# A change to a kernel

A Trainium2 kernel in Tile. Each change is traced through the code before it is run; then its result is given, and at the end why.

## The inputs

From the reference program:

~~~python
D_MODEL = 2048
BATCH = 1
SEQ = 256
DEPTH = 2
HEAD_DIM = 128
D_MIX = D_MODEL
N_HEADS_A = 10
N_HEADS_B = 6
N_HEADS_C = 8
N_HEADS_D = 8
IDX_HEADS = 16
IDX_DIM = 64
TOPK_MAX = 256
DILATED = ((128, 1), (512, 4), (2048, 16))
BLOCK = 128
ROPE_THETA = 10000.0
EPS = 1e-6
A_Q = N_HEADS_A * HEAD_DIM
IDX_Q = IDX_HEADS * IDX_DIM
B_W = N_HEADS_B * HEAD_DIM
C_W = N_HEADS_C * HEAD_DIM
D_W = N_HEADS_D * HEAD_DIM
SPLIT0 = (A_Q, HEAD_DIM, HEAD_DIM, IDX_Q, IDX_DIM, IDX_HEADS, B_W, B_W, B_W, D_MIX)
SPLIT1 = (C_W, C_W, C_W, D_W, D_W, D_W, N_HEADS_D, D_MIX)
IN0 = sum(SPLIT0)
IN1 = sum(SPLIT1)
kernel_name = 'hybrid_dsa_dilated_stickbreak_fox'
F32 = jnp.float32
_drawn_inputs = setup_inputs
def setup_inputs(seed: int = 0) -> dict:
    key = jax.random.key(seed)
    ks = jax.random.split(key, 10)
    nrm = jax.random.normal
    return {
        'x': nrm(ks[0], (BATCH, SEQ, D_MODEL), F32),
        'norm0': 1.0 + 0.02 * nrm(ks[1], (D_MODEL,), F32),
        'w_in0': nrm(ks[2], (D_MODEL, IN0), F32) * D_MODEL ** -0.5,
        'w_out0': nrm(ks[3], (D_MIX, D_MODEL), F32) * D_MIX ** -0.5,
        'norm1': 1.0 + 0.02 * nrm(ks[4], (D_MODEL,), F32),
        'w_in1': nrm(ks[5], (D_MODEL, IN1), F32) * D_MODEL ** -0.5,
        'b_f1': 2.0 + 0.5 * nrm(ks[6], (N_HEADS_D,), F32),
        'w_out1': nrm(ks[7], (D_MIX, D_MODEL), F32) * D_MIX ** -0.5,
        'norm_f': 1.0 + 0.02 * nrm(ks[8], (D_MODEL,), F32),
    }
def setup_inputs(seed=0):
    import zlib
    import numpy as np
    out = dict(_drawn_inputs(seed))
    spreads = {}
    factors = {'norm0': 3.924, 'norm1': 5.709, 'norm_f': 2.864}
    for name, (base, spread) in spreads.items():
        noise = np.random.default_rng([zlib.crc32(name.encode()), seed]).standard_normal(out[name].shape)
        drawn = base * np.exp(spread * noise) if base else spread * noise
        out[name] = __import__('jax').numpy.asarray(drawn.astype(out[name].dtype))
    for name, factor in factors.items():
        out[name] = (out[name] * factor).astype(out[name].dtype)
    return out
~~~

## The kernel

This version passes the check below.

~~~python
import numpy as np
import concourse.bass as bass
import concourse.tile as tile
from concourse import mybir
from concourse._compat import with_exitstack
F32 = mybir.dt.float32
BF16 = mybir.dt.bfloat16
F32R = mybir.dt.float32r
AF = mybir.ActivationFunctionType
OP = mybir.AluOpType
PSUM = bass.MemoryType.PSUM
P = 128
NT = 2
SEQ = 256
D = 2048
KT = D // P
HD = 128
HA, HB, HC, HDD = 10, 6, 8, 8
NI, DI = 16, 64
TOPK = 64
EPS = 1e-6
BIG = 1.0e30
O0 = np.cumsum([0, HA * HD, HD, HD, NI * DI, DI, NI, HB * HD, HB * HD, HB * HD]).tolist()
O1 = np.cumsum([0, HC * HD, HC * HD, HC * HD, HDD * HD, HDD * HD, HDD * HD, HDD]).tolist()
ORDER0 = ["B0", "K", "I0", "I1", "B1", "B2", "B3", "A0", "A2", "A4", "A6", "A8", "B4", "B5"]
ORDER1 = ["C0", "F1", "G1"] + [f"C{h}" for h in range(2, HC)] + [f"D{h}" for h in range(HDD)]
YPOS = {}
for _n in ORDER0:
    if _n[0] in "AB":
        for _j in range(2 if _n[0] == "A" else 1):
            YPOS[f"{_n[0]}{int(_n[1]) + _j}"] = len(YPOS)
def _inter(base, dim):
    half = dim // 2
    r = np.empty(dim, np.int64)
    r[0::2] = base + np.arange(half)
    r[1::2] = base + half + np.arange(half)
    return r
def _run_of(base, h):
    return np.arange(base + h * HD, base + (h + 1) * HD)
def _cols0(n):
    qa, ka, va, iq, ik, iw, qb, kb, vb, g = O0
    h = int(n[1:] or 0)
    if n == "K":
        p = [_inter(ka, HD), _run_of(va, 0), _inter(ik, DI), np.arange(iw, iw + NI)]
    elif n[0] == "I":
        p = [_inter(iq + (8 * h + i) * DI, DI) for i in range(8)]
    elif n[0] == "B":
        p = [_inter(qb + h * HD, HD), _inter(kb + h * HD, HD), _run_of(vb, h), _run_of(g, HA + h)]
    else:
        p = [_inter(qa + h * HD, HD), _inter(qa + (h + 1) * HD, HD), _run_of(g, h), _run_of(g, h + 1)]
    return np.concatenate(p)
def _cols1(n):
    qc, kc, vc, qd, kd, vd, fl, g = O1
    h = int(n[1:])
    if n[0] == "F":
        p = [_run_of(qc, h), _run_of(kc, h), np.arange(fl, fl + HDD)]
    elif n[0] == "G":
        p = [_run_of(vc, h), _run_of(g, h)]
    elif n[0] == "C":
        p = [_run_of(qc, h), _run_of(kc, h), _run_of(vc, h), _run_of(g, h)]
    else:
        p = [_run_of(qd, h), _run_of(kd, h), _run_of(vd, h), _run_of(g, HC + h)]
    return np.concatenate(p)
FIRST = (1, 1, 2, 2, 2, 2, 2, 2, 2)
REST = (4, 4, 4, 4)
def _plan(widths, first):
    out, off = [], 0
    for i, w in enumerate(widths):
        pc, kt = [], 0
        for n in (FIRST if (first and i == 0) else REST):
            pc.append((off, kt, n))
            off += P * n * w
            kt += n
        out.append((w, pc))
    return out
def _tile_w(w, cols, plan):
    parts = []
    for c, (_, pc) in zip(cols, plan):
        wc = w[:, c]
        for _, kt, n in pc:
            parts.append(wc[kt * P:(kt + n) * P].reshape(n, P, -1).transpose(1, 0, 2).reshape(-1))
    return np.ascontiguousarray(np.concatenate(parts))
C0 = [_cols0(n) for n in ORDER0]
C1 = [_cols1(n) for n in ORDER1]
CO = [np.arange(i * 512, (i + 1) * 512) for i in range(4)]
PL0 = _plan([len(c) for c in C0], True)
PL1 = _plan([len(c) for c in C1], False)
PLO = _plan([512] * 4, False)
ROWS0 = np.concatenate([_run_of(0, int(n[1]) + (HA if n[0] == "B" else 0)) for n in YPOS])
CW = 1792
RW = 1280
def _consts():
    q = np.arange(P)[:, None]
    k = np.arange(P)[None, :]
    f = np.float32
    tri = (q <= k).astype(f)
    one = np.ones((P, P), f)
    ntri = -(q >= k).astype(f)
    caus = np.where(k <= q, 0.0, BIG).astype(f)
    nmask = np.concatenate([caus, np.zeros((P, P), f), caus], 1)
    def dil(d):
        c = (d >= 0) & (d <= 128)
        c = c.astype(np.int64) + ((d >= 0) & (d % 4 == 0)) + ((d >= 0) & (d % 16 == 0))
        return np.where(c > 0, -np.log(np.maximum(c, 1).astype(np.float64)), BIG).astype(f)
    bmask = np.concatenate([dil(q - k), dil(q + P - np.arange(SEQ)[None, :])], 1)
    sm = np.where(q < k, 0.0, -BIG).astype(f)
    smask = np.concatenate([sm, sm, np.zeros((P, P), f)], 1)
    return np.ascontiguousarray(np.concatenate([np.eye(P, dtype=f), tri, one, ntri, -one, nmask, bmask, smask], 1))
def _rope():
    f = np.float32
    pos = np.arange(SEQ).astype(f)
    def tab(dim):
        half = dim // 2
        inv = (f(10000.0) ** (-np.arange(half, dtype=f) / f(half))).astype(f)
        ang = pos[:, None] * inv[None, :]
        c, s = np.cos(ang).astype(f), np.sin(ang).astype(f)
        return np.repeat(c, 2, 1), np.stack([-s, s], -1).reshape(SEQ, dim)
    c, s = tab(HD)
    sc = f(-(HD ** -0.5))
    t = np.concatenate([c * sc, c, s * sc, s], 1).astype(f)
    ci, si = tab(DI)
    t = np.concatenate([t, ci, si], 1)
    return np.ascontiguousarray(t.reshape(NT, P, -1).transpose(1, 0, 2).reshape(P, -1))
@with_exitstack
def trunk(ctx, tc, x, xT, g1, w0, wo0, w1, wo1, bf, gf, consts, rope, out):
    nc = tc.nc
    cp = ctx.enter_context(tc.tile_pool(name="cp", bufs=1))
    wp = ctx.enter_context(tc.tile_pool(name="wp", bufs=3))
    hp = ctx.enter_context(tc.tile_pool(name="hp", bufs=2))
    dr = ctx.enter_context(tc.tile_pool(name="dr", bufs=1, space=bass.MemoryType.DRAM))
    pj = ctx.enter_context(tc.tile_pool(name="pj", bufs=2, space=PSUM))
    pa = ctx.enter_context(tc.tile_pool(name="pa", bufs=2, space=PSUM))
    ctx.enter_context(tc.manual_schedule())
    cons = cp.tile([P, CW], F32, name="cons")
    rt = cp.tile([P, NT, RW // 2], F32, name="rt")
    xs = cp.tile([P, NT, D], F32, name="xs")
    x0 = hp.tile([P, KT + SEQ], F32, name="x0", tag="u2", bufs=1)
    g0 = x0[:, 0:KT]
    gn1 = cp.tile([P, KT], F32, name="gn1")
    bfs = cp.tile([P, HDD], F32, name="bfs")
    ident = cons[:, 0:128]
    tri1 = cons[:, 128:384]
    tri = cons[:, 128:256]
    ones = cons[:, 256:384]
    ntri = cons[:, 384:512]
    nones = cons[:, 512:640]
    nmask = cons[:, 640:1024]
    bmask = cons[:, 1024:1408]
    smask = cons[:, 1408:1792]
    xh = cp.tile([P, KT, SEQ], F32R, name="xh")
    xl = cp.tile([P, KT, SEQ], F32R, name="xl")
    yh = cp.tile([P, KT, SEQ], F32R, name="yh")
    yl = cp.tile([P, KT, SEQ], F32R, name="yl")
    ss = cp.tile([P, 3, NT, 5], F32, name="ss")
    rstd = cp.tile([P, 3, NT], F32, name="rstd")
    mhalf = cp.tile([P, NT], F32, name="mhalf")
    nc.vector.memset(ss, 0.0)
    one1 = cp.tile([P, 1], F32, name="one1")
    hr0 = cp.tile([P, NT], F32, name="hr0")
    rr = cp.tile([P, 2, NT], F32, name="rr")
    nr1 = cp.tile([P, NT], F32, name="nr1")
    vA = hp.tile([P, NT, P], F32, name="vA", tag="vt", bufs=1)
    kA = cp.tile([P, SEQ], F32, name="kA")
    ikh = cp.tile([P, 2, SEQ], F32R, name="ikh")
    ikl = cp.tile([P, 2, SEQ], F32R, name="ikl")
    iw = cp.tile([P, NT, NI], F32, name="iw")
    score = cp.tile([P, 384], F32, name="score")
    nbA = score
    logf = cp.tile([P, NT, HDD], F32, name="logf")
    cq = cp.tile([P, NT, HDD], F32, name="cq")
    cT = cp.tile([HDD, SEQ], F32, name="cT")
    cTd = dr.tile([HDD, SEQ], F32, name="cTd")
    r0, r1, r2 = rstd[:, 0, :], rstd[:, 1, :], rstd[:, 2, :]
    BLK = ((0, slice(0, P)), (1, slice(P, 384)))
    jobs = [(w0, PL0[i], n, 0) for i, n in enumerate(ORDER0)]
    jobs += [(wo0, PLO[i], f"P{i}", 1) for i in range(4)]
    jobs += [(w1, PL1[i], n, 0) for i, n in enumerate(ORDER1)]
    jobs += [(wo1, PLO[i], f"Q{i}", 1) for i in range(4)]
    pieces, halves = [], []
    for ji, (wd, (w, pc), _, _) in enumerate(jobs):
        for off, kt0, n in pc:
            for j0 in range(0, n, 2):
                halves.append((ji, len(pieces), kt0 + j0, j0, min(2, n - j0)))
            pieces.append((wd, off, n, w))
    raws, parts = {}, {}
    st = {"load": 0, "split": 0}
    def load():
        i = st["load"]
        if i == len(pieces):
            return
        st["load"] += 1
        wd, off, n, w = pieces[i]
        if i < len(FIRST):
            load_xT(sum(FIRST[:i]))
        if n == 1:
            raws[i] = hp.tile([P, n * w], F32, name="raw", tag="rl")
        else:
            raws[i] = wp.tile([P, n * w], F32, name="raw", tag="raw")
        nc.sync.dma_start(raws[i], wd[off:off + P * n * w].rearrange("(p f) -> p f", p=P))
        if i == len(FIRST):
            nc.sync.dma_start(rt.rearrange("p a b -> p (a b)"), rope)
        if i == len(FIRST) + 1:
            nc.sync.dma_start(cons, consts)
    def split(upto):
        while st["split"] < min(upto, len(halves)):
            i = st["split"]
            st["split"] += 1
            ji, pi, kt, j0, m = halves[i]
            w = pieces[pi][3]
            if jobs[ji][2] == "Q3" and kt < 8:
                hi = xh.rearrange("p a b -> p (a b)")[:, kt * w:(kt + m) * w]
                lo = xl.rearrange("p a b -> p (a b)")[:, kt * w:(kt + m) * w]
            else:
                hi = wp.tile([P, m * w], F32R, name="whi", tag="whi", bufs=4)
                lo = wp.tile([P, m * w], F32R, name="wlo", tag="wlo", bufs=4)
            if ji == 0:
                feed0(kt, m)
            rw = raws[pi][:, j0 * w:(j0 + m) * w]
            nc.scalar.activation(hi, rw, AF.Copy)
            nc.vector.tensor_tensor(lo, rw, hi.bitcast(F32), op=OP.subtract)
            parts[i] = (hi, lo)
            if i + 1 == len(halves) or halves[i + 1][1] != pi:
                load()
    side = []
    clock = {"t": 0.0}
    def start(g):
        n = next(g, None)
        if n is not None:
            side.append([g, n])
    def advance(by):
        for e in list(side):
            e[1] -= by
            if e[1] <= 0:
                try:
                    e[1] = next(e[0])
                except StopIteration:
                    side.remove(e)
    def tick(w):
        clock["t"] += w / 512
        if clock["t"] >= 0.99:
            clock["t"] -= 1.0
            advance(1)
    AHEAD = 3
    hidx = [0]
    def product(o, a, b, wh, wl, kt):
        nc.tensor.matmul(o, a, wh, start=(kt == 0), stop=False)
        nc.tensor.matmul(o, a, wl, start=False, stop=False)
        nc.tensor.matmul(o, b, wh, start=False, stop=(kt == KT - 1))
    def project(ji):
        _, (w, _), name, which = jobs[ji]
        ah, al = (yh, yl) if which else (xh, xl)
        ps = [pj.tile([P, 512], F32, name=f"pj{th}", tag=f"pj{th}") for th in range(NT)]
        mine = [i for i in range(hidx[0], len(halves)) if halves[i][0] == ji]
        hidx[0] = mine[-1] + 1
        def kts(i, ths, cs=slice(0, w)):
            _, _, kt0, _, m = halves[i]
            hi, lo = parts[i]
            for j in range(m):
                kt = kt0 + j
                for th in ths:
                    t = slice(th * P, (th + 1) * P)
                    product(ps[th][:, cs], ah[:, kt, t], al[:, kt, t], hi[:, j * w:(j + 1) * w][:, cs],
                            lo[:, j * w:(j + 1) * w][:, cs], kt)
                tick(w * len(ths) / 2)
        if name == "Q3":
            for i in mine:
                split(i + 1 + AHEAD)
                kts(i, (0,))
            finish(ps, 0)
            for c2 in range(2):
                if c2:
                    ps[1] = pj.tile([P, 512], F32, name="pj1", tag="pj1")
                for i in mine:
                    kts(i, (1,), slice(c2 * 256, (c2 + 1) * 256))
                tail(ps, c2)
            finish(ps, 1)
            return ps
        for i in mine:
            split(i + 1 + AHEAD)
            kts(i, (0, 1))
        return ps
    def rotate(dst, src, cos, sin, r, m):
        n = r * m
        t1 = hp.tile([P, 512], F32, name="rot1", tag="rt1")
        t2 = hp.tile([P, 512], F32, name="rot2", tag="rt2")
        pair = lambda a: a.rearrange("p (r m two) -> p r m two", r=r, two=2)
        wide = lambda a: a.rearrange("p (r m) -> p r m", r=r)
        cb = cos.unsqueeze(1).to_broadcast([P, r, m]) if r > 1 else wide(cos)
        sb = sin.rearrange("p (m two) -> p m two", two=2).unsqueeze(1)
        sb = sb.to_broadcast([P, r, m // 2, 2]) if r > 1 else pair(sin)
        nc.vector.tensor_tensor(wide(t1[:, 0:n]), wide(src), cb, op=OP.mult)
        nc.vector.tensor_tensor(pair(t2[:, 0:n]), pair(src)[:, :, :, ::-1], sb, op=OP.mult)
        nc.gpsimd.tensor_tensor(dst, t1[:, 0:n], t2[:, 0:n], op=OP.add)
    def turn(srcs):
        pt = pa.tile([P, 512], F32, name="tp", tag="tp", bufs=2)
        for i, s in enumerate(srcs):
            nc.tensor.transpose(pt[:, i * P:(i + 1) * P], s, ident)
        return pt
    def qk_turned(qk):
        pt = turn([qk[:, 0:P], qk[:, 256:384], qk[:, P:256], qk[:, 384:512]])
        qkT = hp.tile([P, 512], F32, name="qkT", tag="qkT")
        nc.scalar.activation(qkT, pt, AF.Copy)
        return qkT
    def weigh_out(pT, vs, u, sc, kt):
        po = pa.tile([P, SEQ], F32, name="o", tag="o", bufs=1)
        nc.tensor.matmul(po[:, 0:P], pT[0], vs[0], start=True, stop=True)
        nc.tensor.matmul(po[:, P:SEQ], pT[1], vs[0], start=True, stop=False)
        nc.tensor.matmul(po[:, P:SEQ], pT[2], vs[1], start=False, stop=True)
        y = hp.tile([P, SEQ], F32, name="y", tag="y", bufs=2)
        for th in range(NT):
            t = slice(th * P, (th + 1) * P)
            nc.vector.scalar_tensor_tensor(y[:, t], po[:, t], sc[:, th:th + 1], u[:, t], op0=OP.mult, op1=OP.mult)
        yield 2 if kt == KT - 1 else 3
        pt = turn([y[:, 0:P], y[:, P:SEQ]])
        nc.scalar.activation(yh[:, kt, :], pt[:, 0:SEQ], AF.Copy)
        nc.vector.tensor_tensor(yl[:, kt, :], pt[:, 0:SEQ], yh[:, kt, :].bitcast(F32), op=OP.subtract)
    def softmax_head(qT, kT, nb, vs, u, rs, kt):
        pS = pa.tile([P, 384], F32, name="s", tag="s", bufs=1)
        nc.tensor.matmul(pS[:, 0:P], qT[:, 0:P], kT[:, 0:P], start=True, stop=True)
        nc.tensor.matmul(pS[:, P:384], qT[:, P:SEQ], kT[:, 0:SEQ], start=True, stop=True)
        sn = hp.tile([P, 384], F32, name="sn", tag="sn", bufs=2)
        nm = hp.tile([P, NT], F32, name="nm", tag="nm", bufs=2)
        pr = hp.tile([P, 384], F32, name="pr", tag="pr", bufs=2)
        l = hp.tile([P, NT], F32, name="l", tag="l", bufs=2)
        for th, s in BLK:
            nc.vector.tensor_tensor_reduce(sn[:, s], pS[:, s], nb[:, s], op0=OP.add, op1=OP.min, scale=1.0,
                                           scalar=3.0e38, accum_out=nm[:, th:th + 1])
            nc.scalar.activation(pr[:, s], sn[:, s], AF.Exp, scale=-1.0, bias=nm[:, th:th + 1],
                                 accum_out=l[:, th:th + 1])
        yield 3
        pt = turn([pr[:, 0:P], pr[:, P:SEQ], pr[:, SEQ:384]])
        pT = hp.tile([P, 384], F32, name="pT", tag="pT", bufs=2)
        nc.scalar.activation(pT, pt[:, 0:384], AF.Copy)
        sc = hp.tile([P, NT], F32, name="sc", tag="sc", bufs=2)
        nc.vector.reciprocal(sc, l)
        nc.vector.tensor_tensor(sc, sc, rs, op=OP.mult)
        yield 2
        yield from weigh_out([pT[:, i * P:(i + 1) * P] for i in range(3)], vs, u, sc, kt)
    def sumsq(i, th, c):
        j = hp.tile([P, 512], F32, name="sq", tag="rt1")
        nc.scalar.activation(j, xs[:, th, c * 512:(c + 1) * 512], AF.Square, accum_out=ss[:, i, th, c:c + 1])
    def norm(i, ths=slice(0, NT)):
        r = rstd[:, i, ths]
        nc.vector.tensor_reduce(r, ss[:, i, ths, :], axis=mybir.AxisListType.X, op=OP.add)
        nc.vector.tensor_scalar(r, r, 1.0 / D, EPS, op0=OP.mult, op1=OP.add)
        nc.gpsimd.tensor_tensor(r, r, mhalf[:, ths], op=OP.pow)
    xst, psq = {}, []
    xsum = hp.tile([P, 2, SEQ], F32, name="xsum", tag="rt2")
    def load_xT(kt):
        if kt == 0:
            nc.sync.dma_start(x0, xT[:, 0:KT + SEQ])
            return
        lo, n = kt, 3 if kt == 1 else 2
        if kt == 1:
            xst["a"] = hp.tile([P, 3, SEQ], F32, name="xst", tag="ih", bufs=1)
            t, i = xst["a"], 0
        elif kt in (4, 6):
            if kt == 4:
                xst["b"] = hp.tile([P, 4, SEQ], F32, name="xst", tag="il", bufs=1)
            t, i = xst["b"], kt - 4
        elif kt >= 8:
            t, i = hp.tile([P, 2, SEQ], F32, name="xst", tag=("qk", "qkT")[(kt - 8) // 4]), 0
        else:
            return
        nc.sync.dma_start(t[:, i:i + n, :].rearrange("p a b -> p (a b)"), xT[:, KT + lo * SEQ:KT + (lo + n) * SEQ])
        for j in range(n):
            xst[kt + j] = (t, i + j)
    def xcols(kt, m):
        if kt == 0:
            return x0[:, KT:].unsqueeze(1)
        t, i = xst[kt]
        return t[:, i:i + m, :]
    def feed0(kt, m):
        for k in range(kt, kt + m):
            a = xcols(k, 1)[:, 0, :]
            if k == 0:
                nc.vector.tensor_scalar(xh[:, k, :], a, g0[:, k:k + 1], None, op0=OP.mult)
            else:
                nc.scalar.activation(xh[:, k, :], a, AF.Copy, scale=g0[:, k:k + 1])
            nc.vector.scalar_tensor_tensor(xl[:, k, :], a, g0[:, k:k + 1], xh[:, k, :].bitcast(F32),
                                           op0=OP.mult, op1=OP.subtract)
        for k in (kt,):
            to = xsum[:, k % 2:k % 2 + m, :]
            if k < 2:
                nc.gpsimd.tensor_tensor(to, xcols(k, m), xcols(k, m), op=OP.mult)
                continue
            sq = hp.tile([P, m, SEQ], F32, name="xsq", tag="rt1")
            nc.gpsimd.tensor_tensor(sq, xcols(k, m), xcols(k, m), op=OP.mult)
            nc.gpsimd.tensor_tensor(to, to, sq, op=OP.add)
    def norm0():
        yield 4
        for th in range(NT):
            psq.append(pa.tile([P, 1], F32, name="ssq", tag=("s", "o")[th], bufs=1))
            for j in range(2):
                nc.tensor.matmul(psq[th], xsum[:, j, th * P:(th + 1) * P], one1, start=(j == 0), stop=(j == 1))
        for th in range(NT):
            nc.vector.tensor_scalar(r0[:, th:th + 1], psq[th], 1.0 / D, EPS, op0=OP.mult, op1=OP.add)
        nc.gpsimd.tensor_tensor(r0, r0, mhalf, op=OP.pow)
        for th in range(NT):
            nc.vector.tensor_scalar(rt[:, th, :], rt[:, th, :], r0[:, th:th + 1], None, op0=OP.mult)
        nc.vector.tensor_scalar(hr0, r0, 0.5, None, op0=OP.mult)
    def head_b(ps, h):
        qk = hp.tile([P, 512], F32, name="qk", tag="qk")
        v = hp.tile([P, NT, P], F32, name="v", tag="v")
        u = hp.tile([P, SEQ], F32, name="u", tag="u")
        tg = hp.tile([P, SEQ], F32, name="tg", tag="tg")
        for th in range(NT):
            t = slice(th * P, (th + 1) * P)
            rotate(qk[:, th * 256:(th + 1) * 256], ps[th][:, 0:256], rt[:, th, 0:256], rt[:, th, 256:512], 1, 256)
            nc.scalar.activation(tg[:, t], ps[th][:, 384:512], AF.Tanh, scale=hr0[:, th:th + 1])
            nc.scalar.activation(v[:, th], ps[th][:, 256:384], AF.Copy, scale=r0[:, th:th + 1])
        for th in range(NT):
            t = slice(th * P, (th + 1) * P)
            nc.vector.scalar_tensor_tensor(u[:, t], tg[:, t], 1.0, ps[th][:, 384:512], op0=OP.add, op1=OP.mult)
        yield 4
        qkT = qk_turned(qk)
        yield 2
        yield from softmax_head(qkT[:, 0:256], qkT[:, 256:512], bmask, [v[:, 0], v[:, 1]], u, hr0, YPOS[f"B{h}"])
    def keys_a(ps):
        kr = hp.tile([P, 512], F32, name="kr", tag="qk")
        for th in range(NT):
            rotate(kr[:, th * P:(th + 1) * P], ps[th][:, 0:P], rt[:, th, P:2 * P], rt[:, th, 3 * P:4 * P], 1, P)
            o = 256 + th * P
            rotate(kr[:, o:o + DI], ps[th][:, 256:320], rt[:, th, 512:576], rt[:, th, 576:640], 1, DI)
            nc.gpsimd.tensor_copy(kr[:, o + DI:o + P], kr[:, o:o + DI])
            nc.scalar.activation(vA[:, th, :], ps[th][:, P:2 * P], AF.Copy, scale=r0[:, th:th + 1])
            nc.vector.tensor_scalar(iw[:, th, :], ps[th][:, 320:336], r0[:, th:th + 1], None, op0=OP.mult)
        yield 4
        pt = turn([kr[:, i * P:(i + 1) * P] for i in range(4)])
        nc.scalar.activation(kA, pt[:, 0:256], AF.Copy)
        for j in range(2):
            d = slice(j * DI, (j + 1) * DI)
            nc.scalar.activation(ikh[d, j], pt[d, 256:512], AF.Copy)
            nc.vector.tensor_tensor(ikl[d, j], pt[d, 256:512], ikh[d, j].bitcast(F32), op=OP.subtract)
    def index(ps, c):
        qr = [hp.tile([P, 512], F32, name="iqr", tag="qk") for _ in range(NT)]
        ih = hp.tile([P, NT, 512], F32R, name="ih", tag="ih", bufs=1)
        il = hp.tile([P, NT, 512], F32R, name="il", tag="il", bufs=1)
        for th in range(NT):
            rotate(qr[th], ps[th], rt[:, th, 512:576], rt[:, th, 576:640], 8, DI)
        yield 3
        for th in range(NT):
            pt = turn([qr[th][:, i * P:(i + 1) * P] for i in range(4)])
            nc.scalar.activation(ih[:, th], pt, AF.Copy)
            nc.vector.tensor_tensor(il[:, th], pt, ih[:, th].bitcast(F32), op=OP.subtract)
            yield 2
        for h2 in range(4):
            for th, s in BLK:
                n = P * (th + 1)
                pS = pa.tile([P, 512], F32, name="s", tag="s", bufs=1)
                o = pS[:, 0:2 * n].rearrange("p (a b) -> p a b", a=2)
                a = slice(h2 * P, (h2 + 1) * P)
                nc.tensor.matmul(o, ih[:, th, a], ikh[:, :, 0:n], start=True, stop=False)
                nc.tensor.matmul(o, ih[:, th, a], ikl[:, :, 0:n], start=False, stop=False)
                nc.tensor.matmul(o, il[:, th, a], ikh[:, :, 0:n], start=False, stop=True)
                rl = hp.tile([P, 512], F32, name="rl", tag="rl")
                nc.scalar.activation(rl[:, 0:2 * n], pS[:, 0:2 * n], AF.Relu, scale=DI ** -0.5 * NI ** -0.5)
                for j in range(2):
                    h = 8 * c + 2 * h2 + j
                    first = h == 0
                    nc.vector.scalar_tensor_tensor(score[:, s], rl[:, j * n:(j + 1) * n], iw[:, th, h:h + 1],
                                                   nmask[:, s] if first else score[:, s],
                                                   op0=OP.mult, op1=OP.subtract if first else OP.add)
                yield 1
    def best():
        for r in range(TOPK // 8):
            for th, s in BLK:
                m8 = hp.tile([P, 8], F32, name="m8", tag="m8")
                nc.vector.max(m8, score[:, s])
                nc.vector.match_replace(score[:, s], m8, score[:, s], -3.0e38)
                yield 2
        nc.vector.tensor_scalar(nbA, score, -2.0e38, BIG, op0=OP.is_gt, op1=OP.mult)
        nc.vector.tensor_tensor(nbA, nbA, nmask, op=OP.max)
    def both(a, b):
        yield from a
        yield from b
    def heads_a(ps, h):
        qk = hp.tile([P, 512], F32, name="qk", tag="qk")
        u = hp.tile([P, 2, NT, P], F32, name="u2", tag="u2", bufs=1)
        for th in range(NT):
            rotate(qk[:, th * 256:(th + 1) * 256], ps[th][:, 0:256], rt[:, th, 0:P], rt[:, th, 256:384], 2, P)
            tg = hp.tile([P, 256], F32, name="tg", tag="tg")
            nc.scalar.activation(tg, ps[th][:, 256:512], AF.Tanh, scale=hr0[:, th:th + 1])
            nc.vector.scalar_tensor_tensor(u[:, :, th, :], tg.rearrange("p (a b) -> p a b", a=2), 1.0,
                                           ps[th][:, 256:512].rearrange("p (a b) -> p a b", a=2),
                                           op0=OP.add, op1=OP.mult)
        yield 4
        qkT = qk_turned(qk)
        yield 2
        hs = [softmax_head(qkT[:, j * 256:(j + 1) * 256], kA, nbA, [vA[:, 0], vA[:, 1]],
                           u[:, j].rearrange("p a b -> p (a b)"), hr0, YPOS[f"A{h + j}"]) for j in range(2)]
        start(delay(hs[1], 2))
        yield from hs[0]
    def delay(g, n):
        yield n
        yield from g
    def residual(ps, i, c, ths=(0, 1)):
        for th in ths:
            s = xs[:, th, c * 512:(c + 1) * 512]
            nc.vector.tensor_tensor(s, ps[th], s, op=OP.add)
            sumsq(i, th, c)
            if i == 2 and c < 3:
                nc.gpsimd.tensor_tensor(s, s, gb[c // 2][:, (c % 2) * 512:(c % 2 + 1) * 512], op=OP.mult)
    def feed1(ps, c):
        residual(ps, 1, c)
        yield 2
        for k2 in range(c * 4, c * 4 + 4, 2):
            pt = pa.tile([P, 2, SEQ], F32, name="tp", tag="tp", bufs=2)
            for j in range(2):
                for th in range(NT):
                    nc.tensor.transpose(pt[:, j, th * P:(th + 1) * P], xs[:, th, (k2 + j) * P:(k2 + j + 1) * P], ident)
            for j in range(2):
                kt = k2 + j
                gs = gn1[:, kt:kt + 1]
                nc.scalar.activation(xh[:, kt, :], pt[:, j, :], AF.Copy, scale=gs)
                nc.vector.scalar_tensor_tensor(xl[:, kt, :], pt[:, j, :], gs, xh[:, kt, :].bitcast(F32),
                                               op0=OP.mult, op1=OP.subtract)
            yield 1
        if c == 3:
            norm(1)
            nc.vector.tensor_scalar(rr[:, 0], r1, HD ** -0.5, None, op0=OP.mult)
            nc.vector.tensor_scalar(rr[:, 1], r1, -(HD ** -0.5), None, op0=OP.mult)
            nc.vector.tensor_scalar(nr1, r1, -1.0, None, op0=OP.mult)
    def scaled_qk(ps, sgn):
        qk = hp.tile([P, 512], F32, name="qk", tag="qk")
        for th in range(NT):
            nc.scalar.activation(qk[:, th * 256:th * 256 + P], ps[th][:, 0:P], AF.Copy, scale=rr[:, sgn, th:th + 1])
            nc.vector.tensor_scalar(qk[:, th * 256 + P:(th + 1) * 256], ps[th][:, P:256], r1[:, th:th + 1], None,
                                    op0=OP.mult)
        return qk
    def vg1(ps, o):
        v = hp.tile([P, NT, P], F32, name="v", tag="v")
        u = hp.tile([P, SEQ], F32, name="u", tag="u")
        e = hp.tile([P, SEQ], F32, name="e", tag="tg")
        for th in range(NT):
            t = slice(th * P, (th + 1) * P)
            nc.scalar.activation(e[:, t], ps[th][:, o + P:o + 256], AF.Exp, scale=nr1[:, th:th + 1])
            nc.scalar.activation(v[:, th], ps[th][:, o:o + P], AF.Copy, scale=r1[:, th:th + 1])
        nc.vector.tensor_scalar(e, e, 1.0, 3.0e38, op0=OP.add, op1=OP.min)
        nc.vector.reciprocal(e, e)
        for th in range(NT):
            t = slice(th * P, (th + 1) * P)
            nc.vector.tensor_tensor(u[:, t], ps[th][:, o + P:o + 256], e[:, t], op=OP.mult)
        return v, u
    def forget(ps):
        z = hp.tile([P, NT, HDD], F32, name="fz", tag="fz", bufs=1)
        e = hp.tile([P, NT, HDD], F32, name="fe", tag="fe", bufs=1)
        flat = lambda t: t.rearrange("p a b -> p (a b)")
        for th in range(NT):
            nc.vector.scalar_tensor_tensor(z[:, th], ps[th][:, 256:264], r1[:, th:th + 1], bfs,
                                           op0=OP.mult, op1=OP.add)
        nc.scalar.activation(e, z, AF.Abs)
        nc.scalar.activation(e, e, AF.Exp, scale=-1.0)
        nc.scalar.activation(e, e, AF.Ln, bias=1.0)
        nc.vector.scalar_tensor_tensor(flat(logf), flat(z), 0.0, flat(e), op0=OP.min, op1=OP.subtract)
        yield 5
        pc = pa.tile([P, 512], F32, name="s", tag="s", bufs=1)
        nc.tensor.matmul(pc[:, 0:HDD], tri, logf[:, 0], start=True, stop=True)
        nc.tensor.matmul(pc[:, HDD:2 * HDD], ones, logf[:, 0], start=True, stop=False)
        nc.tensor.matmul(pc[:, HDD:2 * HDD], tri, logf[:, 1], start=False, stop=True)
        nc.tensor.matmul(pc[0:HDD, 256:512], logf[:, 0], tri1, start=True, stop=False)
        nc.tensor.matmul(pc[0:HDD, 384:512], logf[:, 1], tri, start=False, stop=True)
        nc.vector.tensor_copy(flat(cq), pc[:, 0:2 * HDD])
        nc.vector.tensor_copy(cT, pc[0:HDD, 256:512])
        nc.gpsimd.dma_start(cTd, cT)
    def forget_bias(h):
        cb = hp.tile([P, SEQ], F32, name="cb", tag="rl")
        nc.gpsimd.dma_start(cb, cTd[h:h + 1, :].to_broadcast([P, SEQ]))
        nb = hp.tile([P, 384], F32, name="nb", tag="nb")
        yield 6
        nc.vector.scalar_tensor_tensor(nb[:, 0:P], cb[:, 0:P], cq[:, 0, h:h + 1], nmask[:, 0:P],
                                       op0=OP.subtract, op1=OP.add)
        nc.vector.scalar_tensor_tensor(nb[:, P:384], cb, cq[:, 1, h:h + 1], nmask[:, P:384],
                                       op0=OP.subtract, op1=OP.add)
        biases[h] = nb
    biases = {}
    def stick_head(qkT, v, u, kt):
        qT, kT = qkT[:, 0:256], qkT[:, 256:512]
        pZ = pa.tile([P, 384], F32, name="s", tag="s", bufs=1)
        nc.tensor.matmul(pZ[:, P:384], kT[:, 0:P], qT, start=True, stop=True)
        nc.tensor.matmul(pZ[:, 0:P], kT[:, P:256], qT[:, P:256], start=True, stop=True)
        z = hp.tile([P, 384], F32, name="z", tag="sn")
        nc.vector.tensor_tensor(z, pZ, smask, op=OP.add)
        sp = hp.tile([P, 384], F32, name="sp", tag="pr")
        nc.scalar.activation(sp, z, AF.Abs)
        nc.scalar.activation(sp, sp, AF.Exp, scale=-1.0)
        nc.scalar.activation(sp, sp, AF.Ln, bias=1.0)
        nc.vector.scalar_tensor_tensor(sp, z, 0.0, sp, op0=OP.max, op1=OP.add)
        hi, lo = sph[:, P:512], spl[:, P:512]
        nc.scalar.activation(hi, sp, AF.Copy)
        nc.vector.tensor_tensor(lo, sp, hi.bitcast(F32), op=OP.subtract)
        yield 5
        pW = pa.tile([P, 384], F32, name="s", tag="s", bufs=1)
        nc.tensor.matmul(pW, tris[0], hi, start=True, stop=False)
        nc.tensor.matmul(pW, tris[0], lo, start=False, stop=False)
        nc.tensor.matmul(pW[:, P:384], tris[1], sph[:, 0:256], start=False, stop=False)
        nc.tensor.matmul(pW[:, P:384], tris[1], spl[:, 0:256], start=False, stop=True)
        w = hp.tile([P, 384], F32, name="wT", tag="pT")
        nc.vector.tensor_tensor(w, pW, z, op=OP.add)
        nc.scalar.activation(w, w, AF.Exp)
        yield 3
        yield from weigh_out([w[:, P:256], w[:, 256:384], w[:, 0:P]], [v[:, 0], v[:, 1]], u, r1, kt)
    def head_c(ps, h):
        qk = scaled_qk(ps, 0)
        v, u = vg1(ps, 256)
        yield 2
        qkT = qk_turned(qk)
        yield 2
        yield from stick_head(qkT, v, u, h)
    def head_cf(ps, qk):
        v, u = vg1(ps, 0)
        yield 2
        qkT = qk_turned(qk)
        yield 2
        yield from stick_head(qkT, v, u, 1)
    def head_d(ps, h):
        qk = scaled_qk(ps, 1)
        v, u = vg1(ps, 256)
        yield 2
        qkT = qk_turned(qk)
        yield 2
        yield from softmax_head(qkT[:, 0:256], qkT[:, 256:512], biases[h], [v[:, 0], v[:, 1]], u, r1, HC + h)
    def tail(ps, c2):
        s = xs[:, 1, 1536 + c2 * 256:1536 + (c2 + 1) * 256]
        nc.vector.tensor_tensor(s, ps[1][:, c2 * 256:(c2 + 1) * 256], s, op=OP.add)
        j = hp.tile([P, 512], F32, name="sq", tag="rt1")
        nc.scalar.activation(j[:, 0:256], s, AF.Square, accum_out=ss[:, 2, 1, 3 + c2:4 + c2])
    def finish(ps, th):
        if th == 0:
            residual(ps, 2, 3, (th,))
        norm(2, slice(th, th + 1))
        r = r2[:, th:th + 1]
        blk = lambda c: xs[:, th, c * 512:(c + 1) * 512]
        dst = lambda c: out[th * P:(th + 1) * P, c * 512:(c + 1) * 512]
        nc.vector.tensor_scalar(blk(0), blk(0), r, None, op0=OP.mult)
        nc.sync.dma_start(dst(0), blk(0))
        nc.scalar.activation(blk(1), blk(1), AF.Copy, scale=r)
        nc.scalar.dma_start(dst(1), blk(1))
        nc.vector.scalar_tensor_tensor(blk(3), blk(3), r, gb[1][:, 512:1024], op0=OP.mult, op1=OP.mult)
        nc.sync.dma_start(dst(3), blk(3))
        nc.scalar.activation(blk(2), blk(2), AF.Copy, scale=r)
        nc.sync.dma_start(dst(2), blk(2))
    warm = hp.tile([P, 512], BF16, name="warm", tag="u")
    nc.vector.memset(warm, 0.0)
    pw = pa.tile([P, 512], F32, name="s", tag="s", bufs=1)
    for _ in range(10):
        nc.tensor.matmul(pw, warm[:, 0:P], warm, start=True, stop=True)
    nc.vector.memset(mhalf, -0.5)
    nc.vector.memset(one1, 1.0)
    nc.scalar.activation(hr0, mhalf, AF.Copy)
    for _ in range(5):
        load()
    split(2)
    gb, held = [], None
    for ji, (_, _, name, _) in enumerate(jobs):
        ps = project(ji)
        k, h = name[0], int(name[1:] or 0)
        if name == "B0":
            nc.gpsimd.memset(ikh.bitcast(F32), 0.0)
            nc.gpsimd.memset(ikl.bitcast(F32), 0.0)
        if name == "I1":
            nc.gpsimd.dma_start(gn1, g1)
            nc.gpsimd.dma_start(bfs, bf)
            for th in range(NT):
                nc.gpsimd.dma_start(xs[:, th, :], x[th * P:(th + 1) * P, :])
        if name == "P0":
            sph = hp.tile([P, 512], F32R, name="sph", tag="ih", bufs=1)
            spl = hp.tile([P, 512], F32R, name="spl", tag="il", bufs=1)
            for t in (sph, spl):
                nc.gpsimd.memset(t[:, 0:P].bitcast(F32), 0.0)
            tt = hp.tile([P, 2, P], F32R, name="tris", tag="vt", bufs=1)
            nc.scalar.preload_act_table_set("natural_log_exp_and_others")
            tris = [tt[:, 0], tt[:, 1]]
            nc.scalar.activation(tris[0], ntri, AF.Copy)
            nc.scalar.activation(tris[1], nones, AF.Copy)
        if name == "D1":
            for c in range(2):
                gb.append(hp.tile([P, 1024], F32, name="gb", tag=("ih", "il")[c], bufs=1))
                nc.gpsimd.dma_start(gb[c], gf[:, c * 1024:(c + 1) * 1024])
        if name == "B0":
            start(both(norm0(), head_b(ps, 0)))
        elif k == "B":
            start(head_b(ps, h))
        elif k == "K":
            start(keys_a(ps))
        elif k == "I":
            start(both(index(ps, h), best()) if h else index(ps, h))
        elif k == "A":
            start(heads_a(ps, h))
        elif k == "P":
            start(feed1(ps, h))
        elif k == "F":
            held = scaled_qk(ps, 0)
            start(forget(ps))
        elif k == "G":
            start(head_cf(ps, held))
        elif k == "C":
            start(head_c(ps, h))
        elif k == "D":
            start(head_d(ps, h))
        elif k == "Q" and h < 3:
            residual(ps, 2, h)
        if name == "C7" or (k == "D" and h < HDD - 1):
            start(delay(forget_bias(h + 1 if k == "D" else 0), 1))
def kernel(x, norm0, w_in0, w_out0, norm1, w_in1, b_f1, w_out1, norm_f):
    import concourse.bacc as _bacc
    from concourse.bass_utils import run_bass_kernel_spmd as _run
    a = lambda t: np.ascontiguousarray(np.asarray(t))
    w0, wo0, w1, wo1 = (np.asarray(t) for t in (w_in0, w_out0, w_in1, w_out1))
    ins = [
        ("x", a(x).reshape(SEQ, D)),
        ("xT", np.concatenate([np.asarray(norm0).reshape(KT, P).T,
                               a(x).reshape(SEQ, KT, P).transpose(2, 1, 0).reshape(P, KT * SEQ)], axis=1)),
        ("norm1", a(np.asarray(norm1).reshape(KT, P).T)),
        ("w_in0", _tile_w(w0, C0, PL0)),
        ("w_out0", _tile_w(wo0[ROWS0], CO, PLO)),
        ("w_in1", _tile_w(w1, C1, PL1)),
        ("w_out1", _tile_w(wo1, CO, PLO)),
        ("b_f1", a(np.broadcast_to(np.asarray(b_f1)[None, :], (P, HDD)))),
        ("norm_f", a(np.broadcast_to(np.asarray(norm_f)[None, :], (P, D)))),
        ("consts", _consts()),
        ("rope", _rope()),
    ]
    nc = _bacc.Bacc("TRN2", target_bir_lowering=False, num_devices=1)
    arrays, aps = {}, []
    for name, v in ins:
        arrays[f"in_{name}_dram"] = v
        aps.append(nc.dram_tensor(f"in_{name}_dram", v.shape, mybir.dt.from_np(v.dtype), kind="ExternalInput").ap())
    aps.append(nc.dram_tensor("out_0_dram", (SEQ, D), F32, kind="ExternalOutput").ap())
    with tile.TileContext(nc) as tc:
        trunk(tc, *aps)
    r = _run(nc, [arrays], core_ids=[0])
    return r.results[0]["out_0_dram"].reshape(1, SEQ, D)
~~~

## The check

Each version is built for the chip and then run in the instruction-level simulator with its race detector on. The run must end, and the outputs must be finite and agree with the reference within bounds. A version can fail by a data race, a semaphore race, a deadlock, NaN or inf, wrong values, a read of memory that it has not written, or a refusal by the build. The simulator fills memory that was never written with NaN and refuses most reads of bytes that still belong to an earlier tile. Tile gives a tile its slot at its first write; tiles of one tag take their slots in the order in which the code first writes them, while other ready work may be reordered; a deadlock over slots is found when the kernel is built.

## Change 1, to the kernel above

~~~diff
--- before.py
+++ after.py
@@ -104,7 +104,7 @@
         return np.where(c > 0, -np.log(np.maximum(c, 1).astype(np.float64)), BIG).astype(f)
     bmask = np.concatenate([dil(q - k), dil(q + P - np.arange(SEQ)[None, :])], 1)
     sm = np.where(q < k, 0.0, -BIG).astype(f)
-    smask = np.concatenate([sm, sm, np.zeros((P, P), f)], 1)
+    smask = np.concatenate([sm, np.zeros((P, P), f), sm], 1)
     return np.ascontiguousarray(np.concatenate([np.eye(P, dtype=f), tri, one, ntri, -one, nmask, bmask, smask], 1))
 def _rope():
     f = np.float32
@@ -160,9 +160,11 @@
     rr = cp.tile([P, 2, NT], F32, name="rr")
     nr1 = cp.tile([P, NT], F32, name="nr1")
     vA = hp.tile([P, NT, P], F32, name="vA", tag="vt", bufs=1)
-    kA = cp.tile([P, SEQ], F32, name="kA")
-    ikh = cp.tile([P, 2, SEQ], F32R, name="ikh")
-    ikl = cp.tile([P, 2, SEQ], F32R, name="ikl")
+    kA = hp.tile([P, P], F32, name="kA", tag="kA", bufs=1)
+    kAh = hp.tile([P, SEQ], F32R, name="kAh", tag="kAh", bufs=1)
+    kAl = hp.tile([P, SEQ], F32R, name="kAl", tag="kAl", bufs=1)
+    ikh = hp.tile([P, 2, SEQ], F32R, name="ikh", tag="ikh", bufs=1)
+    ikl = hp.tile([P, 2, SEQ], F32R, name="ikl", tag="ikl", bufs=1)
     iw = cp.tile([P, NT, NI], F32, name="iw")
     score = cp.tile([P, 384], F32, name="score")
     nbA = score
@@ -296,11 +298,22 @@
         for i, s in enumerate(srcs):
             nc.tensor.transpose(pt[:, i * P:(i + 1) * P], s, ident)
         return pt
-    def qk_turned(qk):
-        pt = turn([qk[:, 0:P], qk[:, 256:384], qk[:, P:256], qk[:, 384:512]])
-        qkT = hp.tile([P, 512], F32, name="qkT", tag="qkT")
-        nc.scalar.activation(qkT, pt, AF.Copy)
-        return qkT
+    def qk_turned(srcs):
+        pt = turn(srcs)
+        f = hp.tile([P, 256], F32, name="qkf", tag="qkf", bufs=1)
+        hi = hp.tile([P, 384], F32R, name="qkh", tag="qkh", bufs=1)
+        lo = hp.tile([P, 384], F32R, name="qkl", tag="qkl", bufs=1)
+        nc.scalar.activation(hi, pt[:, P:512], AF.Copy)
+        nc.scalar.activation(f, pt[:, 0:256], AF.Copy)
+        nc.vector.tensor_tensor(lo, pt[:, P:512], hi.bitcast(F32), op=OP.subtract)
+        return f, hi, lo
+    def three(o, ah, al, bh, bl):
+        nc.tensor.matmul(o, ah, bh, start=True, stop=False)
+        nc.tensor.matmul(o, ah, bl, start=False, stop=False)
+        nc.tensor.matmul(o, al, bh, start=False, stop=True)
+    def qk_of(t):
+        f, hi, lo = t
+        return f[:, 0:P], f[:, P:256], hi[:, 256:384], lo[:, 256:384], hi[:, 0:256], lo[:, 0:256]
     def weigh_out(pT, vs, u, sc, kt):
         po = pa.tile([P, SEQ], F32, name="o", tag="o", bufs=1)
         nc.tensor.matmul(po[:, 0:P], pT[0], vs[0], start=True, stop=True)
@@ -314,10 +327,11 @@
         pt = turn([y[:, 0:P], y[:, P:SEQ]])
         nc.scalar.activation(yh[:, kt, :], pt[:, 0:SEQ], AF.Copy)
         nc.vector.tensor_tensor(yl[:, kt, :], pt[:, 0:SEQ], yh[:, kt, :].bitcast(F32), op=OP.subtract)
-    def softmax_head(qT, kT, nb, vs, u, rs, kt):
+    def softmax_head(qk, nb, vs, u, rs, kt):
+        q0, k0, q1h, q1l, kh, kl = qk
         pS = pa.tile([P, 384], F32, name="s", tag="s", bufs=1)
-        nc.tensor.matmul(pS[:, 0:P], qT[:, 0:P], kT[:, 0:P], start=True, stop=True)
-        nc.tensor.matmul(pS[:, P:384], qT[:, P:SEQ], kT[:, 0:SEQ], start=True, stop=True)
+        nc.tensor.matmul(pS[:, 0:P], q0, k0, start=True, stop=True)
+        three(pS[:, P:384], q1h, q1l, kh, kl)
         sn = hp.tile([P, 384], F32, name="sn", tag="sn", bufs=2)
         nm = hp.tile([P, NT], F32, name="nm", tag="nm", bufs=2)
         pr = hp.tile([P, 384], F32, name="pr", tag="pr", bufs=2)
@@ -359,7 +373,7 @@
                 xst["b"] = hp.tile([P, 4, SEQ], F32, name="xst", tag="il", bufs=1)
             t, i = xst["b"], kt - 4
         elif kt >= 8:
-            t, i = hp.tile([P, 2, SEQ], F32, name="xst", tag=("qk", "qkT")[(kt - 8) // 4]), 0
+            t, i = hp.tile([P, 2, SEQ], F32, name="xst", tag=("qk", "rt1")[(kt - 8) // 4]), 0
         else:
             return
         nc.sync.dma_start(t[:, i:i + n, :].rearrange("p a b -> p (a b)"), xT[:, KT + lo * SEQ:KT + (lo + n) * SEQ])
@@ -413,9 +427,9 @@
             t = slice(th * P, (th + 1) * P)
             nc.vector.scalar_tensor_tensor(u[:, t], tg[:, t], 1.0, ps[th][:, 384:512], op0=OP.add, op1=OP.mult)
         yield 4
-        qkT = qk_turned(qk)
-        yield 2
-        yield from softmax_head(qkT[:, 0:256], qkT[:, 256:512], bmask, [v[:, 0], v[:, 1]], u, hr0, YPOS[f"B{h}"])
+        t = qk_turned([qk[:, 0:P], qk[:, P:256], qk[:, 384:512], qk[:, 256:384]])
+        yield 2
+        yield from softmax_head(qk_of(t), bmask, [v[:, 0], v[:, 1]], u, hr0, YPOS[f"B{h}"])
     def keys_a(ps):
         kr = hp.tile([P, 512], F32, name="kr", tag="qk")
         for th in range(NT):
@@ -427,7 +441,9 @@
             nc.vector.tensor_scalar(iw[:, th, :], ps[th][:, 320:336], r0[:, th:th + 1], None, op0=OP.mult)
         yield 4
         pt = turn([kr[:, i * P:(i + 1) * P] for i in range(4)])
-        nc.scalar.activation(kA, pt[:, 0:256], AF.Copy)
+        nc.scalar.activation(kA, pt[:, 0:P], AF.Copy)
+        nc.scalar.activation(kAh, pt[:, 0:256], AF.Copy)
+        nc.vector.tensor_tensor(kAl, pt[:, 0:256], kAh.bitcast(F32), op=OP.subtract)
         for j in range(2):
             d = slice(j * DI, (j + 1) * DI)
             nc.scalar.activation(ikh[d, j], pt[d, 256:512], AF.Copy)
@@ -485,9 +501,16 @@
                                            ps[th][:, 256:512].rearrange("p (a b) -> p a b", a=2),
                                            op0=OP.add, op1=OP.mult)
         yield 4
-        qkT = qk_turned(qk)
-        yield 2
-        hs = [softmax_head(qkT[:, j * 256:(j + 1) * 256], kA, nbA, [vA[:, 0], vA[:, 1]],
+        pt = turn([qk[:, 0:P], qk[:, P:256], qk[:, 256:384], qk[:, 384:512]])
+        f = hp.tile([P, 256], F32, name="qqf", tag="qkf", bufs=1)
+        hi = hp.tile([P, 256], F32R, name="qqh", tag="qkh", bufs=1)
+        lo = hp.tile([P, 256], F32R, name="qql", tag="qkl", bufs=1)
+        nc.scalar.activation(hi, pt[:, 256:512], AF.Copy)
+        nc.scalar.activation(f, pt[:, 0:256], AF.Copy)
+        nc.vector.tensor_tensor(lo, pt[:, 256:512], hi.bitcast(F32), op=OP.subtract)
+        yield 2
+        js = [slice(j * P, (j + 1) * P) for j in range(2)]
+        hs = [softmax_head((f[:, js[j]], kA, hi[:, js[j]], lo[:, js[j]], kAh, kAl), nbA, [vA[:, 0], vA[:, 1]],
                            u[:, j].rearrange("p a b -> p (a b)"), hr0, YPOS[f"A{h + j}"]) for j in range(2)]
         start(delay(hs[1], 2))
         yield from hs[0]
@@ -566,7 +589,7 @@
     def forget_bias(h):
         cb = hp.tile([P, SEQ], F32, name="cb", tag="rl")
         nc.gpsimd.dma_start(cb, cTd[h:h + 1, :].to_broadcast([P, SEQ]))
-        nb = hp.tile([P, 384], F32, name="nb", tag="nb")
+        nb = hp.tile([P, 384], F32, name="nb", tag=("ikh", "ikl")[h % 2], bufs=1)
         yield 6
         nc.vector.scalar_tensor_tensor(nb[:, 0:P], cb[:, 0:P], cq[:, 0, h:h + 1], nmask[:, 0:P],
                                        op0=OP.subtract, op1=OP.add)
@@ -574,11 +597,11 @@
                                        op0=OP.subtract, op1=OP.add)
         biases[h] = nb
     biases = {}
-    def stick_head(qkT, v, u, kt):
-        qT, kT = qkT[:, 0:256], qkT[:, 256:512]
+    def stick_head(qk, v, u, kt):
+        k1, q1, k0h, k0l, qh, ql = qk
         pZ = pa.tile([P, 384], F32, name="s", tag="s", bufs=1)
-        nc.tensor.matmul(pZ[:, P:384], kT[:, 0:P], qT, start=True, stop=True)
-        nc.tensor.matmul(pZ[:, 0:P], kT[:, P:256], qT[:, P:256], start=True, stop=True)
+        nc.tensor.matmul(pZ[:, 0:P], k1, q1, start=True, stop=True)
+        three(pZ[:, P:384], k0h, k0l, qh, ql)
         z = hp.tile([P, 384], F32, name="z", tag="sn")
         nc.vector.tensor_tensor(z, pZ, smask, op=OP.add)
         sp = hp.tile([P, 384], F32, name="sp", tag="pr")
@@ -593,33 +616,33 @@
         pW = pa.tile([P, 384], F32, name="s", tag="s", bufs=1)
         nc.tensor.matmul(pW, tris[0], hi, start=True, stop=False)
         nc.tensor.matmul(pW, tris[0], lo, start=False, stop=False)
-        nc.tensor.matmul(pW[:, P:384], tris[1], sph[:, 0:256], start=False, stop=False)
-        nc.tensor.matmul(pW[:, P:384], tris[1], spl[:, 0:256], start=False, stop=True)
+        nc.tensor.matmul(pW[:, 0:256], tris[1], sph[:, 0:256], start=False, stop=False)
+        nc.tensor.matmul(pW[:, 0:256], tris[1], spl[:, 0:256], start=False, stop=True)
         w = hp.tile([P, 384], F32, name="wT", tag="pT")
         nc.vector.tensor_tensor(w, pW, z, op=OP.add)
         nc.scalar.activation(w, w, AF.Exp)
         yield 3
-        yield from weigh_out([w[:, P:256], w[:, 256:384], w[:, 0:P]], [v[:, 0], v[:, 1]], u, r1, kt)
+        yield from weigh_out([w[:, 256:384], w[:, P:256], w[:, 0:P]], [v[:, 0], v[:, 1]], u, r1, kt)
     def head_c(ps, h):
         qk = scaled_qk(ps, 0)
         v, u = vg1(ps, 256)
         yield 2
-        qkT = qk_turned(qk)
-        yield 2
-        yield from stick_head(qkT, v, u, h)
+        t = qk_turned([qk[:, 384:512], qk[:, 256:384], qk[:, 0:P], qk[:, P:256]])
+        yield 2
+        yield from stick_head(qk_of(t), v, u, h)
     def head_cf(ps, qk):
         v, u = vg1(ps, 0)
         yield 2
-        qkT = qk_turned(qk)
-        yield 2
-        yield from stick_head(qkT, v, u, 1)
+        t = qk_turned([qk[:, 384:512], qk[:, 256:384], qk[:, 0:P], qk[:, P:256]])
+        yield 2
+        yield from stick_head(qk_of(t), v, u, 1)
     def head_d(ps, h):
         qk = scaled_qk(ps, 1)
         v, u = vg1(ps, 256)
         yield 2
-        qkT = qk_turned(qk)
-        yield 2
-        yield from softmax_head(qkT[:, 0:256], qkT[:, 256:512], biases[h], [v[:, 0], v[:, 1]], u, r1, HC + h)
+        t = qk_turned([qk[:, 0:P], qk[:, P:256], qk[:, 384:512], qk[:, 256:384]])
+        yield 2
+        yield from softmax_head(qk_of(t), biases[h], [v[:, 0], v[:, 1]], u, r1, HC + h)
     def tail(ps, c2):
         s = xs[:, 1, 1536 + c2 * 256:1536 + (c2 + 1) * 256]
         nc.vector.tensor_tensor(s, ps[1][:, c2 * 256:(c2 + 1) * 256], s, op=OP.add)
~~~

### Trace

1. The diff, in order.
- `smask`: column blocks go from [sm, sm, 0] to [sm, 0, sm].
- `kA` shrinks to [P, P]; `kAh`, `kAl`, `ikh`, `ikl` become `hp` tiles, each with its own tag and one slot.
- `qk_turned` takes a source list and returns `f` (256), `hi`, `lo` (384) in tags `qkf`, `qkh`, `qkl`, one slot each. `three` and `qk_of` are new.
- `softmax_head` splits its score matmul: block 0 in F32, block 1 as three F32R matmuls, PSUM tag `s`.
- `load_xT`: the tag for kt 12 and 14 goes from `qkT` to `rt1`.
- `head_b`, `keys_a` and `heads_a` adapt to the new operands.
- `forget_bias`: `nb` goes to tag `ikh` or `ikl`.
- `stick_head`, `head_c`, `head_cf`, `head_d`: new block order.

2. `smask` and `stick_head`. `scaled_qk` leaves q0, k0, q1, k1 at columns 0, 128, 256, 384. `head_c` passes [k1, q1, q0, k0], so `f` = [k1, q1] and `hi` = pt[128:512] = [q1, q0, k0]. `qk_of` then yields k1, q1, k0 high/low, and [q1, q0] high/low. pZ is [k1q1, k0q1, k0q0], which agrees with [sm, 0, sm]. `sph` is [0, k1q1, k0q1, k0q0]; `pW[:, 0:256]` adds `tris[1]` times [0, k1q1], so k0q1 receives the sum over k1. `weigh_out` gets k0q0 = w[256:384], k0q1 = w[128:256], k1q1 = w[0:128], in the order it consumes them. The values hold.

3. PSUM groups there: in both head kinds the 0:128 group is complete (start and stop) before `three` issues start=True on 128:384. By the Trainium skill's PSUM page, a `first_mm` clears written bits over the whole bank, not data, so finished columns keep their values.

4. `head_b` and `head_d` pass [q0, k0, k1, q1]: `f` = [q0, k0], `hi` = [k0, k1, q1]. `softmax_head` receives q0, k0, q1, [k0, k1], which is correct. In `heads_a`, `rotate` leaves [q0h0, q0h1, q1h0, q1h1]; `f` holds the q0 pair and `hi` the q1 pair, and `js[j]` selects one head from each. `kA` is needed only for key block 0. Consistent.

5. Do the single slots `qkf`, `qkh`, `qkl` stall? A 512-wide job gives 16 ticks. `head_b` writes them at T+4 and reads them last at T+6. `heads_a` writes at T+4; hs[0] reads at T+6, hs[1] at T+8. The next writer is 16 ticks later. After `F1` (about 8 ticks) and `G1` (8 ticks), `head_cf` writes at +2 and reads at +4, before the following C head. Each last read precedes the next first write in code order.

6. `nb` in `ikh`/`ikl`: the indexer's reads of those tiles finish in the `index` generators, long before C7. nb0 is first written 7 ticks after C7, nb1 7 ticks after D0, nb2 (the `ikh` slot again) 7 ticks after D1. `head_d(0)` reads nb0 at D0+4. The slots are free in time. The tile is 384 floats in a 512-float slot.

7. Space: `qkT` frees two 2 KiB slots, and the new trio takes 1 + 1.5 + 1.5 KiB. `nb` frees 3 KiB, and the A keys add 1.5 KiB. No growth.

8. `load_xT` into `rt1`. Who else writes that tag early? `feed0` does: `sq = hp.tile([P, m, SEQ], F32, name="xsq", tag="rt1")` for k ≥ 2. `hp` has `bufs=2` and none of the `rt1` tiles overrides it, so there are two slots.

9. Order by hand. FIRST = (1,1,2,2,2,2,2,2,2) gives pieces starting at kt 0, 1, 2, 4, 6, 8, 10, 12, 14. Each is one half, and each half ends in one `load()`, after its `feed0`.
- Five `load()` calls up front: kt 0, 1, 2, 4, 6.
- `split(2)`: half 0, then load kt 8; half 1, then load kt 10. Both go to tag `qk`, filling its two slots. `feed0` at k < 2 uses no `xsq`.
- `project(0)`, first trip, `split(4)`: half 2 runs `feed0(2)`, the first `xsq`, in slot A; then `load()` with i = 7 writes xst(12) in `rt1`, slot B.
- Half 3: `feed0(4)` writes a second `xsq` in A, once the first is finished with by its gpsimd add; then `load()` with i = 8 writes xst(14) in A after that `xsq` is released.
- Second trip, `split(5)`: half 4 runs `feed0(6)`, whose `xsq` is the next first write of tag `rt1`. B holds xst(12) and A holds xst(14).

10. Can either slot free up before `xsq(6)` is written? xst(12) is read in `feed0(12)`, half 7, by `nc.scalar.activation`, the vector op and `nc.gpsimd.tensor_tensor(sq, xcols(k, m), xcols(k, m), op=OP.mult)`. That last read also writes `xsq(12)`, itself an `rt1` tile whose first write comes after those of `xsq(6)`, `xsq(8)` and `xsq(10)`. xst(14) is read likewise by the multiply writing `xsq(14)`, later still. So `xsq(6)` waits for the release of xst(12) or xst(14), and each release waits on a multiply that must follow `xsq(6)` in tag order and in the gpsimd instruction order.

11. Could reordering break the loop? Tiles of one tag are first written in code order, so neither `xsq(12)` nor `xsq(14)` can pass `xsq(6)`. DMA timing does not matter either: both xst tiles claim their slots before `xsq(6)` by that same order. The former tag `qkT` had no other early user, so it carried no such cycle.

12. Weighing: block layouts, masks, PSUM groups, the other single slots and space all close. One fault remains, in the first projection job and independent of timing: both `rt1` slots are held by xst(12) and xst(14) while `xsq(6)` needs one to make progress towards releasing them. It should be met as a slot deadlock when the kernel is built, before any value is computed.

Verdict before the run: it deadlocks (chance of passing: 3 in 100).

### Result

The version deadlocked.

~~~text
DeadlockException: Deadlock detected!
Tile xsq_203 (needed by I-204, InstTensorTensor from kernel.py::402) is waiting for a slot of tag 'rt1' of pool 'hp' (bufs=2); all of that tag's slots are held by xst_172, xst_187.
Tile raw_376 (needed by I-377, InstDMACopy from kernel.py::201) is waiting for a slot of tag 'raw' (without tag= or offset=, a tile's tag is its name) of pool 'wp' (bufs=3); all of that tag's slots are held by raw_279, raw_304, raw_338.
If the tiles on a line above must be live at the same time, raise bufs= for their tag or give some of them another tag.
  line 753, in kernel: with tile.TileContext(nc) as tc:
~~~

## Trying a fix

Step 10 found it. In the message, xst_172 and xst_187 are the kt 12 and 14 tiles holding both 'rt1' slots; xsq_203, written by I-204, is `feed0(6)`'s square. The waiting raw_376 likely only follows from the stopped splits. Both xst tiles need slots outside the squares' tag.

~~~diff
--- before.py
+++ after.py
@@ -373,6 +373,8 @@
                 xst["b"] = hp.tile([P, 4, SEQ], F32, name="xst", tag="il", bufs=1)
             t, i = xst["b"], kt - 4
+        elif kt >= 12:
+            t, i = hp.tile([P, 2, SEQ], F32, name="xst", tag=("ikh", "ikl")[(kt - 12) // 2], bufs=1), 0
         elif kt >= 8:
-            t, i = hp.tile([P, 2, SEQ], F32, name="xst", tag=("qk", "rt1")[(kt - 8) // 4]), 0
+            t, i = hp.tile([P, 2, SEQ], F32, name="xst", tag="qk"), 0
         else:
             return
~~~

The kt 12 and 14 tiles take `ikh` and `ikl`, whose key tiles are first written by the memsets after `project(0)`, when every `feed0` read precedes them. The squares then have `rt1` to themselves. Each xst tile is 2 KiB, exactly the size of those slots, so space does not grow. What remains is a fault in the new F32R score products or their accuracy, which this build stop hid; the layouts recount correctly. Chance of passing: 88 in 100.

The patched version passed the check.

The run confirms the new homes for both tiles and the F32R products within bounds; the patched version was not run on a chip. The patch cures the fault and keeps the change apart from the `rt1` tag of these two tiles. Its cost is that the memsets of `ikh` and `ikl` now also wait for the scalar and vector reads in `feed0`. "Both xst tiles need slots outside the squares' tag" is too strong: with one moved, the squares could take turns in the other `rt1` slot.

## Why change 1 failed

The check's rule decides the case: tiles of one tag are first written in code order, and a slot passes on only after its holder's last use. Two long-lived tiles filled a two-slot tag, and their last readers write later tiles of that same tag. Before the change, `qkT` protected these lines: it had two slots and no other user until the heads, after the feed.

On a chip. The build stops while the instructions are being ordered, so no program exists and nothing reaches a chip.

The trace in hindsight. The expectation of a deadlock was right. Steps 9 and 10 decided it.

Step 5 is false for one head: "`head_b` writes them at T+4 and reads them last at T+6". B0 starts as `both(norm0(), head_b(ps, 0))`, and `norm0` begins with `yield 4`, so it writes at T+8 and reads at T+10. The conclusion survives, because `keys_a` and `index` do not use those tags.

The patched version keeps the block layouts, single-slot tags and `nb` tags that steps 2 to 7 closed, so its pass bears those out in the check. The trace did not foresee the message's second line, on `raw`.

To carry over. When a change moves a long-lived tile to another tag, list that tag's first writes in code order, and check that tiles whose last use depends on a later tile of that tag never hold all its slots when that later tile needs one.
